# A change to a kernel

A Trainium2 kernel in raw Bass. Each change is traced through the code before it is run; then its result is given, and at the end why.

## The inputs

From the reference program:

~~~python
D_MODEL = 1024
BATCH = 1
SEQ = 256
DEPTH = 2
HEAD_DIM = 64
MOBA_HEADS = 8
SB_HEADS = 8
MOBA_WIDTH = MOBA_HEADS * HEAD_DIM
SB_WIDTH = SB_HEADS * HEAD_DIM
ATTN_IN = 3 * (MOBA_WIDTH + SB_WIDTH)
ATTN_OUT = MOBA_WIDTH + SB_WIDTH
MOBA_BLOCK = 256
MOBA_TOPK = 3
MOBA_Q_CHUNK = 32
SB_Q_BLOCK = 128
ROPE_THETA = 500000.0
ROPE_DIMS = HEAD_DIM // 4
GDN_HEADS = 8
GDN_HEAD_DIM = 128
GDN_WIDTH = GDN_HEADS * GDN_HEAD_DIM
GDN_IN = 4 * GDN_WIDTH + 2 * GDN_HEADS
GDN_CONV = 4
GDN_CHUNK = 64
FFN_HIDDEN = -(-8 * D_MODEL // (3 * 256)) * 256
N_EVEN = (DEPTH + 1) // 2
N_ODD = DEPTH // 2
EPS = 1e-6
CTX_LEN = 256
GRID_W = 64
D_FF = 2816
N_MOD = 9
D_MIX = 1024
F_GROUPS = 4
F_GROUP_DIM = 64
F_W = F_GROUPS * F_GROUP_DIM
CONV_HEADS = 4
CONV_HEAD_DIM = 64
CONV_W = CONV_HEADS * CONV_HEAD_DIM
CONV_K = 3
MLA_HEADS = 8
QK_NOPE = 64
QK_ROPE = 32
V_DIM = 64
Q_LORA = 384
KV_LORA = 256
MLA_OUT = MLA_HEADS * V_DIM
ROPE_BASE = 10000.0
AXIS_ROPE = QK_ROPE // 2
Q_BLOCK = 128
def setup_inputs(seed=0):
    out = dict(first_inputs(seed))
    for name, value in second_inputs(seed + 1).items():
        if name != "x":
            out[name + "_2"] = value
    return out
def setup_inputs(seed=0):
    import zlib
    import numpy as np
    out = dict(_drawn_inputs(seed))
    spreads = {}
    factors = {'norm_mix_g': 2.749,
     'gdn_norm_g': 4.95,
     'ctx_2': 3.817,
     'ffn1_norm_2': 8.0,
     'mix_norm_2': 5.676,
     'q_norm_2': 38.927,
     'kv_norm_2': 41.057,
     'ffn2_norm_2': 42.153,
     'final_norm_2': 8.129}
    for name, (base, spread) in spreads.items():
        noise = np.random.default_rng([zlib.crc32(name.encode()), seed]).standard_normal(out[name].shape)
        drawn = base * np.exp(spread * noise) if base else spread * noise
        out[name] = jnp.asarray(drawn.astype(out[name].dtype))
    for name, factor in factors.items():
        out[name] = (out[name] * factor).astype(out[name].dtype)
    return out
~~~

## The kernel

This version passes the check below. Parts that the changes do not touch are left out, as marked.

~~~python
from contextlib import ExitStack
import numpy as np
import concourse.bass as bass
from concourse import mybir
F32 = mybir.dt.float32
F32R = mybir.dt.float32r
I32 = mybir.dt.int32
ACT = mybir.ActivationFunctionType
ALU = mybir.AluOpType
AX_X = mybir.AxisListType.X
P = 128
D = 1024
# ... lines 13 to 265 left out
def build(nc, dram, out, stages):
# ... lines 267 to 270 left out
    with ExitStack() as stack:
# ... lines 272 to 419 left out
        def event(name):
            if name not in done:
                done[name] = sem(name)
            return done[name]
# ... lines 424 to 1107 left out
                                           in1=(ssq if q else rstd)[:, cols(c)], op0=ALU.mult, op1=ALU.mult).then_inc(event("latent_scaled"), 1)
        def latent_lo(dve, layer, k):
            _, dst, c = latent_parts(2 - layer)[k]
            n = 10 * layer + k
            dve.wait_ge(event("latent_hi"), n + 1)
            nc.vector.tensor_tensor(lat_lo[:, dst, cols(c)], tmp[:, n % 4], lat_hi[:, dst, cols(c)].bitcast(F32), ALU.subtract).then_inc(event("lat_written"), 1)
        def convolved_rows(dve, layer, f):
            V = nc.vector
            tokens = (2 - layer) * T
            tap = lambda n: vec[:, vec_at["conv_w_2"] + 6 * layer + 2 * n + f:vec_at["conv_w_2"] + 6 * layer + 2 * n + f + 1]
            u, y = proj2[:, 4 + f, 0:tokens], cv[:, f, 0:tokens]
            link(dve, V.tensor_tensor(u, u, proj2[:, 6 + f, 0:tokens], ALU.mult), "dve")
            link(dve, V.tensor_scalar(y, u, tap(1), None, ALU.mult), "dve")
            for n, to, of in ((0, 1, 0), (2, 0, 1)):
                for c in streams(tokens):
                    a = y[:, c * T + to:c * T + to + T - 1]
                    last = V.scalar_tensor_tensor(out=a, in0=u[:, c * T + of:c * T + of + T - 1], scalar=tap(n), in1=a, op0=ALU.mult, op1=ALU.add)
                link(dve, last, "dve")
        def conv_gated(layer, f):
            y = cv[:, f, 0:(2 - layer) * T]
            nc.vector.tensor_tensor(y, y, proj2[:, 2 + f, 0:(2 - layer) * T], ALU.mult).then_inc(event("conv_mixed"), 1)
        def mixer_step_vector(dve, lin, t):
            V = nc.vector
            layer = lin.weight[1]
            at_, n_s, g0 = MIXER_STEPS[layer], 2 - layer, lin.g0 - lin.more["first"]
            n = n_s * T
            if t == 2:
                dve.wait_ge(event("latents_squared"), 5 * layer + 2)
                V.tensor_tensor(ssq[:, 0:n], sq[:, 0, 0:n], sq[:, 1, 0:n], ALU.add).then_inc(event("latents_added"), 1)
            if t == 3:
                dve.wait_ge(event("latents_squared"), 5 * layer + 3)
                dve.wait_ge(event("latents_added"), 3 * layer + 1)
                V.tensor_tensor(ssq[:, 0:n], ssq[:, 0:n], sq[:, 0, 0:n], ALU.add).then_inc(event("latents_added"), 1)
            if t == at_["kv"] + 2:
                dve.wait_ge(event("latents_squared"), 5 * layer + 5)
                V.tensor_tensor(rstd[:], sq[:, 0, :], sq[:, 1, :], ALU.add).then_inc(event("latents_added"), 1)
            for k in range(*at_["parts"].get(t - 1, (0, 0))):
                latent_lo(dve, layer, k)
            if t == min(at_["parts"]):
                dve.wait_ge(s_h, lin.h_need)
            for k in range(*at_["parts"].get(t, (0, 0))):
                latent_scaled(dve, layer, k)
            if t == at_["rope"]:
                dve.wait_ge(event("k_rotated"), layer + 1)
                link(dve, V.tensor_tensor(tmp2[:], ps[:, 7, 0:T], const("sin2"), ALU.mult), "dve")
                link(dve, V.tensor_tensor(proj2[:, 13, 0:T], proj2[:, 13, 0:T], const("cos2"), ALU.mult), "dve")
                V.tensor_tensor(proj2[:, 13, 0:T], proj2[:, 13, 0:T], tmp2[:], ALU.add).then_inc(event("k_roped"), 1)
            if t == 10:
                dve.wait_ge(s_evac, g0 + t)
                convolved_rows(dve, layer, 0)
            if t == 11:
                dve.wait_ge(s_evac, g0 + t)
                conv_gated(layer, 0)
            if t == 13:
                dve.wait_ge(s_evac, g0 + t)
                convolved_rows(dve, layer, 1)
        def mixer_vector(dve, st):
            V = nc.vector
            layer, n_s = st[1], 2 - st[1]
            hi, lo = mixed_rows(st)
            dve.wait_ge(s_evac, tiles_before(st))
            conv_gated(layer, 1)
            dve.wait_ge(event("conv_mixed"), 2 * layer + 2)
            def conv_lo(f):
                dve.wait_ge(event("conv_hi"), 2 * layer + f + 1)
                return V.tensor_tensor(lo[:, 2 + f, 0:n_s * T], cv[:, f, 0:n_s * T], hi[:, 2 + f, 0:n_s * T].bitcast(F32), ALU.subtract)
            conv_lo(0)
            for i in range(2 * n_s):
                dve.wait_ge(event("mixed_hi"), 4 * layer + i + 1)
                last = V.tensor_tensor(lo[:, i % 2, cols(i // 2)], ps[:, 4 + i, 0:T], hi[:, i % 2, cols(i // 2)].bitcast(F32), ALU.subtract)
            last.then_inc(event("mixed_lo"), 1)
            conv_lo(1).then_inc(s_h, 4 * n_s)
        def mla_units(st):
            units = [(h, 0, 0, 2 * T) for h in range(HEADS)]
            return units + ([(h, T, T, T) for h in range(HEADS)] if st[1] == 0 else [])
        def mla_base(st):
            return 0 if st[1] == 0 else 16
        def rotate_query(pe, lin, h):
            L = lin.weight[1]
            pe.wait_ge(s_evac, lin.g0 + h + 1)
# ... lines 1188 to 1194 stand in the diff
            pe.wait_ge(s_evac, lin.g0 + h + 1)
            if h >= 2:
                pe.wait_ge(event("v_tok2_written"), 8 * L + h - 1)
            for t in range(4):
                last = nc.tensor.transpose(ps[:, 4 + h % 2, t * P:(t + 1) * P], kv[:, h, t * P:(t + 1) * P], ident)
            last.then_inc(event("v2_turned"), 1)
        def values_taken(act, L, h):
            act.wait_ge(event("v2_turned"), 8 * L + h + 1)
            v = ps[:, 4 + h % 2, :].rearrange("p (t n) -> p t n", t=4)[:, :, DH:P]
            nc.scalar.copy(v_tok2[:, :, h * DH:(h + 1) * DH], v).then_inc(event("v_tok2_written"), 1)
            nc.scalar.copy(kv[DH:MLA_QK, h, :], proj2[DH:MLA_QK, 13, :]).then_inc(event("keys_whole"), 1)
        def query_sin_part(dve, L, h):
            r = slice(DH, MLA_QK)
            dve.wait_ge(event("q_rotated"), 8 * L + h + 1)
            nc.vector.tensor_tensor(rot2[r, h % 2], ps[r, 6 + h % 2, 0:T], const("sin2")[r], ALU.mult).then_inc(event("q_sin_part"), 1)
        def query_cos_parts(pool, L):
            r = slice(DH, MLA_QK)
            for h in range(HEADS):
                q = qh[r, h, 0:T]
                pool.wait_ge(event("q_rotated"), 8 * L + h + 1)
                nc.gpsimd.tensor_tensor(q, q, const("cos2")[r], ALU.mult).then_inc(event("q_cos_part"), 1)
        def query_roped(dve, L, h):
            r = slice(DH, MLA_QK)
            q = qh[r, h, 0:T]
            dve.wait_ge(event("q_sin_part"), 8 * L + h + 1)
            dve.wait_ge(event("q_cos_part"), 8 * L + h + 1)
            nc.vector.tensor_tensor(q, q, rot2[r, h % 2], ALU.add).then_inc(event("q_roped"), 1)
        def score_bank(st, i, t):
            return (tiles_before(st) + 2 * (i % 2) + t) % RING
        def mla_scores(pe, st, i):
            units, b0, L = mla_units(st), mla_base(st), mixer_base(st)
            h, q0, k0, nk = units[i]
            if i < 2:
                pe.wait_ge(event("q_roped"), 8 * L + 8)
                pe.wait_ge(s_evac, tiles_before(st) - 2 + 2 * i)
            else:
                pe.wait_ge(event("mla_exps"), b0 + i - 1)
            if i < HEADS:
                pe.wait_ge(event("keys_whole"), 8 * L + h + 1)
            for t in range(NT):
                last = nc.tensor.matmul(ps[:, score_bank(st, i, t), 0:nk], qh[0:MLA_QK, h, q0 + t * P:q0 + (t + 1) * P], kv[0:MLA_QK, h, k0:k0 + nk],
                                        start=True, stop=True)
            last.then_inc(event("mla_scores"), 1)
        def mixed_halves(lin):
            i = stages.index(lin)
            return i > 0 and not isinstance(stages[i - 1], Linear) and stages[i - 1][0] == "mla"
        def mla_tensor(pe, st, tile):
            mm, tr = nc.tensor.matmul, nc.tensor.transpose
            units, b0, L = mla_units(st), mla_base(st), mixer_base(st)
            i = stages.index(st)
            kv_lin, out_lin = stages[i - 1], stages[i + 1]
            turn_values(pe, kv_lin, 6)
            mla_scores(pe, st, 1)
            turn_values(pe, kv_lin, 7)
            def middle(i):
                _, _, _, nk = units[i]
                pe.wait_ge(event("mla_probs"), b0 + i + 1)
                if i == 0:
                    pe.wait_ge(event("v_tok2_written"), 8 * L + 8)
                if i >= 1:
                    pe.wait_ge(event("mla_copied_act"), b0 + i)
                    pe.wait_ge(event("mla_copied_dve"), b0 + i)
                for t in range(NT):
                    for k in range(nk // P):
                        last = tr(ps[:, 4 + t, k * P:(k + 1) * P], p2[:, i % 2, t, k * P:(k + 1) * P], ident)
                last.then_inc(event("mla_turned"), 1)
            def pair_values(b):
                pe.wait_ge(event("mla_copied_act"), b0 + 2 * b + 2)
                pe.wait_ge(event("mla_copied_dve"), b0 + 2 * b + 2)
                if b >= 2:
                    pe.wait_ge(s_h, st[2] + b - 1)
                _, _, k0, nk = units[2 * b]
                for k in range(nk // P):
                    for i in (2 * b, 2 * b + 1):
                        h = units[i][0]
                        r = slice((i % 2) * DH, (i % 2 + 1) * DH)
                        last = mm(ps[r, 6 + b % 2, 0:T], v_tok2[:, k0 // P + k, h * DH:(h + 1) * DH], pt2[:, i % 3, k], start=(k == 0), stop=(k == nk // P - 1))
                last.then_inc(event("mla_pair"), 1)
            def mixed_part(j):
                pe.wait_ge(event("mla_exps"), b0 + n - 1 + j // 2)
                tile(out_lin, j, lambda k: (s_h, st[2]), range(KD // 2))
            n = len(units)
            for i in range(1, n + 2):
                if i + 1 < n:
                    mla_scores(pe, st, i + 1)
                if i == n + 1:
                    mixed_part(2)
                if i >= 3 and i % 2:
                    pair_values((i - 3) // 2)
                if n - 1 <= i < n + 1:
                    mixed_part(i - n + 1)
                if i < n + 1:
                    middle(i - 1)
            mixed_part(3)
        def mla_scalar(act, st):
            units, b0, L = mla_units(st), mla_base(st), mixer_base(st)
            n = len(units)
# ... lines 1292 to 1298 left out
            values_taken(act, L, HEADS - 3)
            act.wait_ge(s_tile, tiles_before(st))
            exps(0)
            values_taken(act, L, HEADS - 2)
            values_taken(act, L, HEADS - 1)
# ... lines 1304 to 2172 left out
~~~

## The check

Each version is built for the chip and then run in the instruction-level simulator with its race detector on. The run must end, and the outputs must be finite and agree with the reference within bounds. A version can fail by a data race, a semaphore race, a deadlock, NaN or inf, wrong values, a read of memory that it has not written, or a refusal by the build. The simulator fills memory that was never written with NaN and refuses most reads of bytes that still belong to an earlier tile.

## Change 1, to the kernel above

~~~diff
--- before.py
+++ after.py
@@ -1188,7 +1188,7 @@
             if h == 0:
                 pe.wait_ge(event("mixed_lo"), L + 1)
             if h >= 2:
-                pe.wait_ge(event("q_roped"), 8 * L + h - 1)
+                pe.wait_ge(event("q_sin_part"), 8 * L + h - 1)
             nc.tensor.matmul(ps[:, 6 + h % 2, 0:T], const("swap2")[0:MLA_QK], qh[0:MLA_QK, h, 0:T], start=True, stop=True).then_inc(event("q_rotated"), 1)
         def turn_values(pe, lin, h):
             L = lin.weight[1]
~~~

### Trace

1. There is one hunk, in `rotate_query`, PE side. For h >= 2 the wait before the swap matmul moves from `q_roped` to `q_sin_part`, with the same target `8 * L + h - 1`. It guards the matmul that writes `ps[:, 6 + h % 2, 0:T]` and reads `qh[0:MLA_QK, h, 0:T]`. Connected memory: banks 6 and 7, `qh`, `rot2`. No shape, increment or allocation changes.

2. Count. `query_sin_part` does `.then_inc(event("q_sin_part"), 1)` once per head, and its own consumer uses `8 * L + h + 1` for head h, so each layer adds 8. At L=0, h=2 the wait is for 1: head 0 is done. At h=5 it is 4: heads 0 to 3. At h=7 it is 6: heads 0 to 5. At L=1, h=2 it is 9: all of layer 0 plus head 0. The target means that head h-2 has finished its sine part.

3. Can the matmul overwrite a bank still being read? Bank `6 + h % 2` last held head h-2. Its reader is `nc.vector.tensor_tensor(rot2[r, h % 2], ps[r, 6 + h % 2, 0:T], ...)`, which carries the `q_sin_part` increment. The increment sits on the reading instruction itself; the PSUM page of the Trainium skill says that engine-attached updates fire on completion. `query_cos_parts` and `query_roped` name only `qh`, `const` and `rot2`, never `ps`. At h=4 the wait for 3 covers head 2's read of bank 6, while head 3's sine part reads bank 7. The bank hazard closes with no collision.

4. Can the matmul read `qh` rows that are already rotated or half rotated? It reads head h only. Pool writes `qh[r, h]` after `pool.wait_ge(event("q_rotated"), 8 * L + h + 1)`, and that is the matmul's own increment. `query_roped` then waits for `q_cos_part` at the same head. Late rotary work on head h-2 touches another index of `qh`. The initial write of head h is still covered by `pe.wait_ge(s_evac, lin.g0 + h + 1)`.

5. What else did the old wait order? `rot2` has two slots. `query_roped(h-2)` reads `rot2[r, h % 2]`, and `query_sin_part(h)` rewrites that slot. Formerly the chain was roped(h-2), matmul h, `q_rotated`, sin(h). Now matmul h needs only sin(h-2), so that semaphore path no longer covers the slot.

6. Could the DVE stream issue sin(h) before roped(h-2)? The calling loop is left out, but the old version settles the order: sin(h) waits for `q_rotated` at h+1, which needed matmul h, which needed roped(h-2). Had the in-order DVE stream placed sin(h) ahead of roped(h-2), that version would have hung; it passes. So roped(h-2) precedes sin(h) in the stream, for example roped(0) before sin(2) and roped(5) before sin(7).

7. Does stream order suffice for a write after a read? The ScalarE/VectorE queues are strict FIFO, and the VectorE page says that the next op does not start until the pipe empties, apart from an op that is not held, which may start earlier. The same page warns that this does not make a read-after-write safe. Here the direction is the reverse: roped(h-2) takes its operands in before the later instruction's output arrives. The slot's next reader, roped(h), waits on `q_sin_part` at 8L+h+1, so the read-after-write is guarded. The values stay right; a detector demanding a semaphore for same-engine write-after-read is the remaining doubt, and the Trainium skill does not say.

8. Deadlock: the new wait needs strictly less than the old, since roped(h-2) itself waits for `q_sin_part` at the same count. No cycle is added.

9. Semaphore race: `q_sin_part` is incremented in the printed code only by DVE, one per head in queue order, so a count of h-1 can be met only by heads 0 to h-2. A second waiter on PE does not disturb it.

10. Later users: `mla_scores` for i < 2 still waits for `q_roped` at `8 * L + 8`, so score matmuls see fully rotated `qh` for all heads, and no reuse of banks 6 or 7 by `pair_values` comes before every sine read. Later units follow on PE behind that wait. The layer 1 counts start from 8, as in step 2.

11. The riskiest new access is sin(h) writing `rot2[r, h % 2]` after roped(h-2) with no semaphore between. DVE program order, forced by the old dependency, closes it. The PSUM overwrite is closed by the increment on `query_sin_part`. The forecast is a pass, with a reported data race on `rot2` as the residual risk.

Verdict before the run: it passes the check (chance of passing: 86 in 100).

### Result

The version failed with a data race.

~~~text
RaceCondition: Single-core race (core 0)
WRITE(rot2_105) without proper synchronization with prior op READ(rot2_105) which is DVE instruction #1661, but this WRITE is only synchronized with DVE instructions through #1658.
Prior Instruction I-25324 : DVE TensorTensor wait:S[q_cos_part]>=1 out=[dt.float32@qh_102_set+262144:[[4096, 32], [1, 256]]] in=[dt.float32@qh_102_set+262144:[[4096, 32], [1, 256]], dt.float32@rot2_105_set+32768:[[512, 32], [1, 256]]] op=AluOpType.add  update:S[q_roped]++1
Current Instruction I-25328 : DVE TensorTensor wait:S[q_rotated]>=3 out=[dt.float32@rot2_105_set+32768:[[512, 32], [1, 256]]] in=[dt.float32@ps_set+265216:[[4096, 32], [1, 256]], dt.float32@consts_set+298179:[[4611, 32], [1, 256]]] op=AluOpType.mult  update:S[q_sin_part]++1
~~~

## Trying a fix

Step 5 found the uncovered `rot2` slot, and step 11 named this race. I-25324, DVE #1661 with `q_cos_part` at 1, is head 0's `query_roped`; I-25328, with `q_rotated` at 3, is head 2's `query_sin_part`. The writer itself must wait for `q_roped`.

~~~diff
--- before.py
+++ after.py
@@ -1207,4 +1207,6 @@
             r = slice(DH, MLA_QK)
             dve.wait_ge(event("q_rotated"), 8 * L + h + 1)
+            if h >= 2:
+                dve.wait_ge(event("q_roped"), 8 * L + h - 1)
             nc.vector.tensor_tensor(rot2[r, h % 2], ps[r, 6 + h % 2, 0:T], const("sin2")[r], ALU.mult).then_inc(event("q_sin_part"), 1)
         def query_cos_parts(pool, L):
~~~

At `8 * L + h - 1` the count covers the roped add of head h-2, so its read of the `rot2` slot has ended before the sine part overwrites it, while the swap matmul keeps its earlier release. The old version forced that add ahead of this sine part in the DVE stream, so the wait should not deadlock. Layer 1's heads 0 and 1 keep the later `mla_scores` ordering. A hidden dependency in left-out lines is the remaining risk, and it looks small. Chance of passing: 93 in 100.

The patched version passed the check.

The run confirms that the added wait removes the reported race and brings no deadlock or wrong values in the simulator; the patched version was not run on a chip. The patch cures the fault: the overwrite of the `rot2` slot now waits for the read's completion. It keeps the whole change and gives up only a possible overlap on DVE between that read and the sine part that rewrites the slot. A wait on `q_roped` in `rotate_query` would also order the pair, but would undo the change.

## Why change 1 failed

The rule comes from the message: DVE queue order does not order a read and a later overwrite for the checker. Before the change the swap matmul waited for `q_roped`, so its `q_rotated` increment carried the finished read back to DVE. The new `q_sin_part` count proves DVE's work through the sine part of head h-2, not roped(h-2), which comes after it in the stream.

Whether a chip is harmed is not settled and not run. VectorE is strict FIFO, but the VectorE page says that an op that is not held can start before the previous one has drained. Its measured stale data are read-after-write cases, not this direction.

The trace in hindsight. Step 7 went wrong, and step 11 repeated it: "DVE program order, forced by the old dependency, closes it." Step 5 had named the exact pair and the lost semaphore path, and step 6 rightly placed the read before the write in the stream.

Step 7 then took issue order for completion order. Strict FIFO does not establish that the earlier op takes its operands in before the later output arrives, and the cited exception for ops that are not held weakens the claim.

The printed code suggested that this kernel does not rely on DVE order alone: `query_roped` waits for `q_sin_part`, which DVE itself increments, and `convolved_rows` passes the last DVE op of each dependent step through `link`, whose body is left out. Those are read-after-write or in-place chains, yet they point to checking for a semaphore path here too. There was none, so the doubt left open in step 7 should have decided the forecast. Steps 2, 3, 4 and 8 hold.

To carry over. When a cross-engine wait is moved to an earlier event, list every buffer that the old event released, including a slot that one engine both reads and rewrites; for each, find a remaining semaphore path from the read's completion to the write or, where one engine does both, an explicit drain between them, and do not accept DVE queue order in its place.
